# A change to a kernel

A Trainium2 kernel in Tile. Each change is traced through the code before it is run; then its result is given, and at the end why.

## The inputs

From the reference program:

~~~python
D_MODEL = 1024
BATCH = 1
SEQ = 1024
DEPTH = 1
MIX_WIDTH = D_MODEL
GMLP_WIDTH = MIX_WIDTH // 2
RWKV_WIDTH = MIX_WIDTH - GMLP_WIDTH
HEAD_DIM = 64
GMLP_HEADS = GMLP_WIDTH // HEAD_DIM
RWKV_HEADS = RWKV_WIDTH // HEAD_DIM
CHUNK = 128
DECAY_LORA = 32
ICLR_LORA = 32
GATE_LORA = 96
RWKV_PROJ = 3 * RWKV_WIDTH + DECAY_LORA + ICLR_LORA + GATE_LORA
IN_WIDTH = 2 * GMLP_WIDTH + RWKV_PROJ
N_GROUPS = 4
EXPERTS_PER_GROUP = 8
N_EXPERTS = N_GROUPS * EXPERTS_PER_GROUP
TOP_K = 2
EXPERT_HIDDEN = 512
MOE_BLOCK = 128
RMS_EPS = 1e-6
LN_EPS = 1e-5
GN_EPS = 64e-5
kernel_name = "hybrid_gmlp_rwkv7_hmoe_block"
~~~

The reference program's inputs, by name, type and shape:

~~~text
x: float32 [1, 1024, 1024]
c: float32 [1, 1024]
ada_w: float32 [1, 1024, 6144]
ada_b: float32 [1, 6144]
norm1_g: float32 [1, 1024]
w_in: float32 [1, 1024, 2720]
gmlp_ln_w: float32 [1, 512]
gmlp_ln_b: float32 [1, 512]
gmlp_ws: float32 [1, 8, 128, 128]
gmlp_bs: float32 [1, 8, 128]
rwkv_mu: float32 [1, 1696]
rwkv_w0: float32 [1, 512]
rwkv_w2: float32 [1, 32, 512]
rwkv_a0: float32 [1, 512]
rwkv_a2: float32 [1, 32, 512]
rwkv_g2: float32 [1, 96, 512]
rwkv_k_k: float32 [1, 512]
rwkv_k_a: float32 [1, 512]
rwkv_r_k: float32 [1, 8, 64]
rwkv_gn_w: float32 [1, 512]
rwkv_gn_b: float32 [1, 512]
w_out: float32 [1, 1024, 1024]
norm2_g: float32 [1, 1024]
router_group_w: float32 [1, 1024, 4]
router_group_b: float32 [1, 4]
router_expert_w: float32 [1, 1024, 32]
router_expert_b: float32 [1, 32]
moe_w_gate: float32 [1, 32, 1024, 512]
moe_w_up: float32 [1, 32, 1024, 512]
moe_w_down: float32 [1, 32, 512, 1024]
final_norm_g: float32 [1024]
~~~

## The kernel

This version passes the check below. Parts that the changes do not touch are left out, as marked.

~~~python
import math
from contextlib import ExitStack
import concourse.bass as bass
import concourse.tile as tile
from concourse import mybir
from concourse.masks import make_identity
from concourse._compat import with_exitstack
F32 = mybir.dt.float32
F32R = mybir.dt.float32r
I32 = mybir.dt.int32
AF = mybir.ActivationFunctionType
OP = mybir.AluOpType
AX = mybir.AxisListType
PSUM = bass.MemoryType.PSUM
DRAM = bass.MemoryType.DRAM
P = 128
D = 1024
S = 1024
KT = D // P
NT = S // P
GW = 512
HD = 64
C = 64
NC_ = S // C
NEXP = 32
NG = 4
EPG = 8
GATE = 96
FH = 512
CAP = 1024
KAPPA = math.exp(-0.5)
RMS_EPS = 1e-6
LN_EPS = 1e-5
GN_EPS = 64e-5
W_GR, W_SOLVE, W_CH = 1.0, 14.0, 0.8
@with_exitstack
def hybrid_block(ctx, tc, a, out, dbg=None):
# ... lines 38 to 40 left out
    const = ctx.enter_context(tc.tile_pool(name="const", bufs=1))
    dram = ctx.enter_context(tc.tile_pool(name="dram", bufs=1, space=DRAM))
    psmm = ctx.enter_context(tc.tile_pool(name="psmm", bufs=2, space=PSUM))
    pst = ctx.enter_context(tc.tile_pool(name="pst", bufs=2, space=PSUM))
    psc = ctx.enter_context(tc.tile_pool(name="psc", bufs=3, space=PSUM))
    psy = ctx.enter_context(tc.tile_pool(name="psy", bufs=1, space=PSUM))
    h2d = dram.tile([S + P, D], F32, name="h2d")
    accd = dram.tile([S + P, D], F32, name="accd")
    yd = [dram.tile([P, KT, S // 2], F32, name=f"yd{i}") for i in range(2)]
    xTd = dram.tile([P, KT, S // 2], F32, name="xTd")
    modd = dram.tile([4, D], F32, name="modd")
    tabd = dram.tile([NEXP * CAP, 2], I32, name="tabd")
    def mm512():
        return psmm.tile([P, 512], F32, name="mm")
    def c512():
        return psc.tile([P, 512], F32, name="pch")
    def t512():
        return pst.tile([P, 512], F32, name="tt")
    ident = const.tile([P, P], F32, name="ident")
    make_identity(nc, ident)
    ones = const.tile([P, P], F32, name="ones")
    nc.vector.memset(ones, 1.0)
    one11 = ones[0:1, 0:1]
    bones = const.tile([P, P], F32, name="bones")
# ... lines 65 to 67 left out
    hones = const.tile([P, 2], F32, name="hones")
# ... lines 69 to 71 left out
    sel = const.tile([P, 4], F32, name="sel")
# ... lines 73 to 75 left out
    up = const.tile([P, P], F32, name="up")
    nc.gpsimd.affine_select(out=up, in_=ones, pattern=[[1, P]], compare_op=OP.is_ge, fill=0.0,
                            base=0, channel_multiplier=-1)
    ups = const.tile([P, P], F32, name="ups")
    nc.gpsimd.affine_select(out=ups, in_=ones, pattern=[[1, P]], compare_op=OP.is_gt, fill=0.0,
                            base=0, channel_multiplier=-1)
    gmask = const.tile([P, P], F32, name="gmask")
# ... lines 83 to 86 left out
    ccol = const.tile([P, 8], F32, name="ccol")
    with tc.tile_pool(name="cr", bufs=1, side="right") as cr:
        crow = cr.tile([8, P], F32, name="crow")
# ... lines 90 to 93 left out
    VN = [("norm1_g", 8), ("rwkv_k_k", 4), ("rwkv_k_a", 4), ("rwkv_r_k", 4),
          ("rwkv_w0", 4), ("rwkv_a0", 4), ("rwkv_gn_w", 4), ("rwkv_gn_b", 4), ("gmlp_ln_w", 4), ("gmlp_ln_b", 4), ("mu", 12)]
    nrow = sum(n for _, n in VN) + 2
    vcol = const.tile([P, nrow], F32, name="vcol")
    vo = {}
    def col(name, i=0):
        j = vo[name] + i
        return vcol[:, j:j + 1]
    nhalf = const.tile([P, 16], F32, name="nhalf")
    nc.vector.memset(nhalf, -0.5)
    omm = const.tile([P, 14], F32, name="omm")
    negkk = const.tile([P, 4], F32, name="negkk")
    omka = const.tile([P, 4], F32, name="omka")
    def rsqrt_small(dst, src, scale, eps, n):
        nc.vector.tensor_scalar(dst, src, scale, eps, op0=OP.mult, op1=OP.add)
        nc.gpsimd.tensor_tensor(dst, dst, nhalf[:, :n], op=OP.pow)
    LW = const.tile([P, GW], F32, name="LW")
    LG = const.tile([GATE, GW], F32, name="LG")
    def small_loads():
        with tc.tile_pool(name="vr", bufs=1) as vr:
            rows = vr.tile([nrow, P], F32, name="rows")
# ... lines 115 to 136 left out
    A1 = const.tile([P, KT], F32, name="A1")
    sh1 = const.tile([P, KT], F32, name="sh1")
    R0 = 2 * GW
    HS = S // 2
    left, right = ExitStack(), ExitStack()
    hp = right.enter_context(tc.tile_pool(name="hp", side="right", bufs=1))
    wpool = right.enter_context(tc.tile_pool(name="wp", side="right", bufs=2))
    gp = right.enter_context(tc.tile_pool(name="gp", side="right", bufs=1))
    xp = right.enter_context(tc.tile_pool(name="xp", side="right", bufs=2))
    def ada_load(s, k, pool, bufs):
        aw = pool.tile([P, D], F32, name="aw", bufs=bufs)
        nc.sync.dma_start(aw, a["ada_w"][k * P:(k + 1) * P, s * D:(s + 1) * D])
        return aw
    def ada_section(s, pool, bufs, ahead=2):
        pm = psy.tile([P, 512], F32, name="py")
# ... lines 152 to 160 left out
        ab = pool.tile([P, 256], F32, name="ab", bufs=1)
        nc.scalar.dma_start(ab[0:P:32, :], a["ada_b"][:, s * D:(s + 1) * D].rearrange("o (j f) -> (o j) f", j=4))
        mr = pool.tile([P, 256], F32, name="mr", bufs=1)
# ... lines 164 to 172 left out
    def mod_cols(s, mr):
        pc = t512()
        for k in range(KT):
            nc.tensor.matmul(pc[:, k:k + 1], mr[:, (k % 2) * P:(k % 2) * P + P], sel[:, k // 2:k // 2 + 1],
                             start=True, stop=True)
        if s == 0:
            nc.vector.tensor_copy(sh1, pc[:, 0:8])
        else:
            nc.vector.scalar_tensor_tensor(A1, pc[:, 0:8], 1.0, vcol[:, vo["norm1_g"]:vo["norm1_g"] + 8],
                                           op0=OP.add, op1=OP.mult)
    def split(hi, lo, raw):
        nc.scalar.activation(hi, raw, AF.Copy)
        nc.vector.tensor_sub(lo, raw, hi.bitcast(F32))
    class Stream:
        def __init__(self):
            self.jobs, self.raws, self.parts = [], {}, {}
            self.nl = self.ns = 0
            self.eng = nc.gpsimd
        def add(self, src, fn, room=None):
            self.jobs.append((src, fn, room))
        def load(self, upto):
            while self.nl < min(upto, len(self.jobs)):
                src = self.jobs[self.nl][0]
                raw = wpool.tile([P, 512], F32, name="wraw", bufs=3)[:, 0:src.shape[1] * src.shape[2]]
                nc.sync.dma_start(raw.rearrange("p (k f) -> p k f", k=src.shape[1]), src)
                self.raws[self.nl] = raw
                self.nl += 1
        def split(self, upto):
            while self.ns < min(upto, len(self.jobs)):
                nk, n = self.jobs[self.ns][0].shape[1:]
                hi = wpool.tile([P, 512], F32R, name="whi", bufs=3)[:, 0:nk * n]
                lo = wpool.tile([P, 512], F32R, name="wlo", bufs=3)[:, 0:nk * n]
                raw = self.raws.pop(self.ns)
                nc.scalar.activation(hi, raw, AF.Copy)
                self.eng.tensor_tensor(lo, raw, hi.bitcast(F32), op=OP.subtract)
                self.parts[self.ns] = tuple(x_.rearrange("p (k f) -> p k f", k=nk) for x_ in (hi, lo))
                self.ns += 1
        def use(self, i):
            self.load(i + 3)
            self.split(i + 2)
            return self.jobs[i][1](*self.parts.pop(i))
    stream = Stream()
    def norm_x(xt):
        ss = xp.tile([P, 2], F32, name="ss", bufs=4)
        for i in range(2):
            nc.scalar.activation(mm512(), xt[:, i * 512:(i + 1) * 512], AF.Square, accum_out=ss[:, i:i + 1])
        nc.vector.tensor_add(ss[:, 0:1], ss[:, 0:1], ss[:, 1:2])
        rsqrt_small(ss[:, 0:1], ss[:, 0:1], 1.0 / D, RMS_EPS, 1)
        nc.vector.tensor_scalar(xt, xt, ss[:, 0:1], None, op0=OP.mult)
    def modulate(dst, src, k, eng):
        if eng is nc.scalar:
            nc.scalar.activation(dst, src, AF.Identity, bias=sh1[:, k:k + 1], scale=A1[:, k:k + 1])
        else:
            nc.vector.tensor_scalar(dst, src, A1[:, k:k + 1], sh1[:, k:k + 1], op0=OP.mult, op1=OP.add)
    H, Z, V = {}, {}, {}
    def new_h(hf):
        H[hf] = (hp.tile([P, KT, HS], F32R, name="hh"), hp.tile([P, KT, HS], F32R, name="hl"))
        return H[hf]
    def x_transposes():
        def load(t):
            xt = xp.tile([P, D], F32, name="aw", bufs=2)
            nc.sync.dma_start(xt, xv[4 + t])
            return xt
        xt = load(0)
        yield
        for t in range(4):
            norm_x(xt)
            yield
            xo = xp.tile([P, D], F32, name="aw", bufs=2).rearrange("p (k t) -> p k t", k=KT)
# ... lines 242 to 251 left out
    def make_h(hf):
        hh, hl = new_h(hf)
        for k in range(0, KT, 2):
            xk = xp.tile([P, D], F32, name="aw", bufs=2).rearrange("p (k t) -> p k t", k=2)
            nc.sync.dma_start(xk, xTd[:, k:k + 2, :])
            h_rows(hh, hl, xk, k, 2)
            yield 0.5
    def h_rows(hh, hl, xk, k0, n):
        for k in range(n):
            modulate(hh[:, k0 + k, :], xk[:, k, :], k0 + k, nc.scalar)
            modulate(xk[:, k, :], xk[:, k, :], k0 + k, nc.vector)
            nc.vector.tensor_sub(hl[:, k0 + k, :], xk[:, k, :], hh[:, k0 + k, :].bitcast(F32))
    def proj_jobs(hf, c0, done, m=P, room=None):
        box = {}
        def half(q, whi, wlo):
# ... lines 267 to 269 left out
            for kk in range(4):
                k = 4 * q + kk
                for j, (w_, h_) in enumerate(((whi, hh), (whi, hl), (wlo, hh))):
                    nc.tensor.matmul(box["ps"][0:m], w_[:, kk, :], h_[:, k, :], start=(k == 0 and j == 0),
                                     stop=(k == KT - 1 and j == 2))
                yield 0.65
            if q == 1:
                r_ = done(box["ps"])
                if r_ is not None:
                    yield from r_
        for q in range(2):
            stream.add(w_in[:, 4 * q:4 * q + 4, c0:c0 + m], lambda hi, lo, q=q: half(q, hi, lo),
                       room if q == 0 else None)
    carry = const.tile([P, 14], F32, name="carry")
    nc.gpsimd.memset(carry, 0.0)
    Sbd = []
    def shift_mix(ps, mi, out_t, rows=slice(0, P)):
        mz = ep.tile([P, HS + 1], F32, name="mz", bufs=1)
        mu_c = vcol[:, vo["mu"] + mi:vo["mu"] + mi + 1]
        nc.gpsimd.tensor_copy(mz[rows, 0:1], carry[rows, mi:mi + 1])
        nc.scalar.activation(mz[rows, 1:HS + 1], ps[rows], AF.Copy, scale=mu_c[rows])
        nc.vector.scalar_tensor_tensor(out_t[rows], ps[rows], omm[rows, mi:mi + 1], mz[rows, 0:HS],
                                       op0=OP.mult, op1=OP.add)
        nc.gpsimd.tensor_copy(carry[rows, mi:mi + 1], mz[rows, HS:HS + 1])
    def e2(tag="e2", bufs=6):
        return ep.tile([P, HS], F32, name=tag, bufs=bufs)
    def lora_jobs(hf):
        o = 64 * hf
        def doneA(ps):
            shift_mix(ps, 12, LZ, rows=slice(o, o + 64))
            nc.scalar.activation(LZ[o:o + 32, :], LZ[o:o + 32, :], AF.Tanh)
            if hf == 0:
                nc.gpsimd.tensor_copy(carry[64:128, 12:13], carry[0:64, 12:13])
        def doneB(ps):
            Z[hf, "G"] = zg = rp.tile([GATE, HS], F32, name="zg", bufs=2)
            shift_mix(ps, 13, zg, rows=slice(0, GATE))
            nc.scalar.activation(zg, zg, AF.Sigmoid)
        proj_jobs(hf, R0 + 1536 - o, doneA, 64 + o)
        proj_jobs(hf, R0 + 1600, doneB, GATE)
    live = [0]
    def rkv_jobs(hf, ct):
        for i in range(3):
            def done(ps, i=i):
                live[0] += 1
                zt = ep.tile([P, HS], F32, name="zv" if i == 2 else "zrk", bufs=4)
                shift_mix(ps, 4 * i + ct, zt)
                Z[hf, ct, i] = zt
            proj_jobs(hf, R0 + 512 * i + ct * P, done, room=lambda: live[0] < 6)
    def store_y(hf, k, src):
        nc.gpsimd.dma_start(yd[hf][:, k, :], src)
    U = {}
    def unit_prelude(hf, cp):
        cts = (2 * cp, 2 * cp + 1)
        X = U[hf, cp] = {"v": []}
        AR = X["AR"] = [rp.tile([P, 8, 2, C], F32, name="AR", bufs=4) for _ in cts]
        yb = X["yb"] = [rp.tile([P, HS], F32, name="yb", bufs=4) for _ in cts]
        nsq = X["nsq"] = rp.tile([P, 32], F32, name="nsq", bufs=2)
        PC = X["PC"] = rp.tile([P, 2, 8], F32, name="PC", bufs=2)
# ... lines 328 to 331 left out
        for l, ct in enumerate(cts):
            cs = slice(ct * P, (ct + 1) * P)
            while (hf, ct, 2) not in Z:
                yield (hf, ct, 2)
            r_, k_, v_ = [Z.pop((hf, ct, i)) for i in range(3)]
# ... lines 337 to 351 left out
            Pi = ep.tile([P, 8, C + 1], F32, name="Pi", bufs=1)
# ... lines 353 to 365 left out
            kb = ep.tile([P, 8, 2, C], F32, name="kb", bufs=2)
# ... lines 367 to 385 left out
    def group_norm(hf, cp, X, py, w):
        cts = (2 * cp, 2 * cp + 1)
        yn = ec.tile([P, 8, HD], F32, name="yn", bufs=1)
        nc.scalar.activation(yn, py.rearrange("p a l (h d) -> p (a l h) d", h=2), AF.Copy)
        st = ec.tile([P, 8, 6], F32, name="gst", bufs=2)
        mv = ec.tile([P, 8, 2], F32, name="gmv", bufs=2)
        rv = ec.tile([P, 8], F32, name="grv", bufs=2)
# ... lines 393 to 412 left out
        for l, ct in enumerate(cts):
            cs = slice(ct * P, (ct + 1) * P)
            yt = ec.tile([P, 256], F32, name="yt", bufs=2)
# ... lines 416 to 424 left out
    def rwkv_unit(hf, cp):
        cts = (2 * cp, 2 * cp + 1)
        X = U.pop((hf, cp))
        AR, kbs, nsq, PC = X["AR"], X["kb"], X["nsq"], X["PC"]
        VU = rp.tile([P, 8, 256], F32, name="VU")
        KB = [rp.tile([P, 8, P], F32, name="KB", bufs=2) for _ in cts]
        GM = rp.tile([P, 32, P], F32, name="GM")
# ... lines 432 to 467 left out
        AY = ec.tile([P, 32, 32], F32, name="AY", bufs=1)
        Tq = ec.tile([64, 32, 32], F32, name="Tq", bufs=1)
        tmp = ec.tile([64, 256], F32, name="tmpq", bufs=1)
# ... lines 471 to 507 left out
        def akv(c):
            pr = c512()
            for l, h, r, o in heads:
                nc.tensor.matmul(pr[64:128, o], GM[0:64, l * 16 + 2 * c + h, 0:64], VU[0:64, c, o], start=(l + h == 0),
                                 stop=(c + hf == 0), skip_group_check=True)
            return pr
        pr = akv(0)
        py = None
        for c in range(8):
# ... lines 517 to 524 left out
            R = ec.tile([P, 256], F32, name="R", bufs=2)
            nc.vector.tensor_copy(R[64:128, :], pr[64:128, 0:256])
            if c % 4 == 0:
                py = psy.tile([P, 512], F32, name="py").rearrange("p (a l f) -> p a l f", a=2, l=2)
            t0 = (c % 2) * 64
            if not first:
                for l, h, r, o in heads:
                    nc.tensor.matmul(py[t0:t0 + 64, (c % 4) // 2, l, r], AR[l][:, c, 1, :], S_old[l][:, r],
                                     start=(c % 4 < 2 and l + h == 0), stop=False, skip_group_check=True)
            yield W_CH
            pu = c512()
# ... lines 536 to 541 left out
            if cg < NC_ - 1:
                pS = c512()
                for l, h, r, o in heads:
                    nc.tensor.matmul(pS[r, o], KB[l][:, c, r], VU[:, c, o], start=True, stop=True)
                for l, h, r, o in heads:
                    if first:
                        nc.vector.tensor_copy(S_new[l][r, r], pS[r, o])
                    else:
                        nc.vector.scalar_tensor_tensor(S_new[l][r, r], S_old[l][r, r], PC[r, l, c:c + 1], pS[r, o],
                                                       op0=OP.mult, op1=OP.add)
            for l, h, r, o in heads:
                nc.tensor.matmul(py[t0:t0 + 64, (c % 4) // 2, l, r], GM[:, l * 16 + 2 * c + h, 64:128], VU[:, c, o],
                                 start=(first and l + h == 0), stop=True, skip_group_check=True)
            if c % 4 == 3:
                bg.append(group_norm(hf, cp, X, py, c // 4))
                next(bg[-1])
            yield W_CH
    O = {}
    Mrun = const.tile([P, NEXP], F32, name="Mrun")
    ebase = const.tile([P, NEXP], F32, name="ebase")
    desc = const.tile([P, EPG], F32, name="desc")
    tokid = const.tile([P, NT], I32, name="tokid")
    tokp1 = const.tile([P, NT], F32, name="tokp1")
    def outproj_setup():
        op = O["op"] = right.enter_context(tc.tile_pool(name="op", bufs=1, side="right"))
        nc.vector.memset(Mrun, 0.0)
        nc.gpsimd.iota(ebase, pattern=[[CAP, NEXP]], base=0, channel_multiplier=0, allow_small_or_imprecise_dtypes=True)
        nc.gpsimd.iota(desc, pattern=[[-1, EPG]], base=EPG, channel_multiplier=0, allow_small_or_imprecise_dtypes=True)
        nc.gpsimd.iota(tokid, pattern=[[P, NT]], base=0, channel_multiplier=1)
        nc.gpsimd.iota(tokp1, pattern=[[P, NT]], base=1, channel_multiplier=1, allow_small_or_imprecise_dtypes=True)
        slotno = O["slotno"] = op.tile([P, P], F32, name="slotno")
        nc.gpsimd.iota(slotno, pattern=[[1, P]], base=0, channel_multiplier=0, allow_small_or_imprecise_dtypes=True)
        for nm, shape in (("gate1", [P, D]), ("A2", [P, D]), ("sh2", [P, D]), ("RW", [P, KT, NG + NEXP]), ("RB", [P, NG + NEXP])):
            O[nm] = op.tile(shape, F32, name=nm)
        nc.gpsimd.dma_start(O["RW"][:, :, 0:NG], a["router_group_w"].rearrange("(p k) f -> p k f", k=KT))
        nc.gpsimd.dma_start(O["RW"][:, :, NG:], a["router_expert_w"].rearrange("(p k) f -> p k f", k=KT))
        nc.gpsimd.dma_start(O["RB"][:, 0:NG], a["router_group_b"].to_broadcast([P, NG]))
        nc.gpsimd.dma_start(O["RB"][:, NG:], a["router_expert_b"].to_broadcast([P, NEXP]))
        n2g = op.tile([P, D], F32, name="x1", bufs=4)
        nc.gpsimd.dma_start(n2g, a["norm2_g"].to_broadcast([P, D]))
        for i_, nm in enumerate(("gate1", "sh2", "A2")):
            nc.gpsimd.dma_start(O[nm], modd[i_:i_ + 1, :].to_broadcast([P, D]))
        nc.vector.scalar_tensor_tensor(O["A2"], O["A2"], 1.0, n2g, op0=OP.add, op1=OP.mult)
    wov = a["w_out"].rearrange("(k p) f -> p k f", p=P)
    def y_split(t, yh, yl, yr):
        nc.scalar.dma_start(yr, yd[t // 4][:, :, (t % 4) * P:(t % 4 + 1) * P])
        nc.scalar.activation(yh, yr, AF.Copy)
        nc.vector.tensor_sub(yl, yr, yh.bitcast(F32))
    def outproj_a():
        op = O["op"]
        yh, yl = new_h("y")
        x1s = []
        for t in range(4):
            ts_ = slice(t * P, (t + 1) * P)
            y_split(t, yh[:, :, ts_], yl[:, :, ts_], xp.tile([P, D], F32, name="aw", bufs=2).rearrange("p (k t) -> p k t", k=KT))
            x1 = op.tile([P, D], F32, name="x1", bufs=4)
            nc.scalar.dma_start(x1, xv[t])
            x1s.append(x1)
            yield 0.5
        box = {}
        def part(cg, q, wh, wl):
            if q == 0:
                box["pz"] = [mm512() for _ in range(2)]
            pz = box["pz"]
            cs = slice(cg * 256, cg * 256 + 256)
            for t in range(4):
                ts_ = slice(t * P, (t + 1) * P)
                o = pz[t // 2][:, (t % 2) * 256:(t % 2) * 256 + 256]
                for kk in range(2):
                    k = 2 * q + kk
                    for j, (h_, w_) in enumerate(((yh, wh), (yh, wl), (yl, wh))):
                        nc.tensor.matmul(o, h_[:, k, ts_], w_[:, kk, :], start=(t % 2 == 0 and k == 0 and j == 0),
                                         stop=(k == KT - 1 and j == 2), skip_group_check=True)
                yield 0.65
            if q < 3:
                return
            gy = op.tile([P, 4, 256], F32, name="gy")
            for i in range(2):
                nc.vector.tensor_tensor(gy[:, 2 * i:2 * i + 2, :], pz[i].rearrange("p (t f) -> p t f", t=2),
                                        O["gate1"][:, cs].unsqueeze(1).to_broadcast([P, 2, 256]), op=OP.mult)
            for t in range(4):
                nc.gpsimd.tensor_tensor(x1s[t][:, cs], x1s[t][:, cs], gy[:, t, :], op=OP.add)
            yield 0.1
        n0 = len(stream.jobs)
        for cg in range(4):
            for q in range(4):
                stream.add(wov[:, 2 * q:2 * q + 2, cg * 256:(cg + 1) * 256], lambda hi, lo, cg=cg, q=q: part(cg, q, hi, lo))
        for i in range(n0, len(stream.jobs)):
            yield from stream.use(i)
        O["x1"] = x1s
    def outproj_b():
        op, ow = O["op"], O["ow"]
        O["tab"] = psy.tile([P, 512], F32, name="py")[:, 0:2 * NEXP]
        yh, yl = new_h("y2")
        for t in range(4):
            ts_ = slice(t * P, (t + 1) * P)
            y_split(4 + t, yh[:, :, ts_], yl[:, :, ts_], xp.tile([P, D], F32, name="aw", bufs=2).rearrange("p (k t) -> p k t", k=KT))
        n0 = len(stream.jobs)
        box = {}
        def part(pair, nh, k, wh, wl):
            if k == 0:
                box["po"] = [mm512() for _ in range(2)]
                if nh == 0:
                    box["x1"] = []
                    box["ss"] = [T([P, 2], "ss2") for _ in range(2)]
                    for i in range(2):
                        x1 = op.tile([P, D], F32, name="x1", bufs=4)
                        nc.scalar.dma_start(x1, xv[4 + 2 * pair + i])
                        box["x1"].append(x1)
            for i in range(2):
                ts_ = slice((2 * pair + i) * P, (2 * pair + i + 1) * P)
                for j, (y_, w_) in enumerate(((yh, wh), (yh, wl), (yl, wh))):
                    nc.tensor.matmul(box["po"][i], y_[:, k, ts_], w_[:, 0, :], start=(k == 0 and j == 0),
                                     stop=(k == KT - 1 and j == 2))
                yield 0.65
            if k < KT - 1:
                return
            ns = slice(nh * 512, nh * 512 + 512)
            gy = op.tile([P, 4, 256], F32, name="gy")
            for i in range(2):
                g_ = gy[:, 2 * i:2 * i + 2, :].rearrange("p a f -> p (a f)")
                nc.vector.tensor_tensor(g_, box["po"][i], O["gate1"][:, ns], op=OP.mult)
                nc.vector.tensor_tensor(box["x1"][i][:, ns], box["x1"][i][:, ns], g_, op=OP.add)
                nc.scalar.activation(g_, box["x1"][i][:, ns], AF.Square, accum_out=box["ss"][i][:, nh:nh + 1])
            yield 0.1
        for pair in range(2):
            for nh in range(2):
                for k in range(KT):
                    stream.add(wov[:, k:k + 1, nh * 512:(nh + 1) * 512],
                               lambda hi, lo, pair=pair, nh=nh, k=k: part(pair, nh, k, hi, lo))
        def tail(t, x1, ss=None):
            h2 = ow.tile([P, D], F32, name="h2", bufs=4)
            second_norm(t, x1, h2, ss)
            for _ in range(6):
                yield
            L = yield from logits(h2, xp.tile([P, D], F32, name="aw", bufs=2))
            yield
            route(t, L)
        stream.eng = nc.vector
        queue = [tail(t, x1) for t, x1 in enumerate(O["x1"])]
        active = []
        def advance():
            if queue and len(active) < 3:
                active.append(queue.pop(0))
            for g in list(active):
                if next(g, "end") == "end":
                    active.remove(g)
        for i in range(n0, len(stream.jobs)):
            advance()
            if (i - n0) % 4 == 3:
                O["extra"]()
            yield from stream.use(i)
            if (i - n0) % 16 == 15:
                queue += [tail(4 + 2 * ((i - n0) // 16) + i_, box["x1"][i_], box["ss"][i_]) for i_ in range(2)]
        while queue or active:
            advance()
    def T(shape, nm, dt=F32):
        return O["op"].tile(shape, dt, name=nm, bufs=2)
    def second_norm(t, x1, h2, ss=None):
        ts_ = slice(t * P, (t + 1) * P)
        tmp = O["ow"].tile([P, D], F32, name="h2n", bufs=1)
        s2 = T([P, 1], "s2")
        if ss is None:
            nc.scalar.activation(tmp, x1, AF.Square, accum_out=s2)
        else:
            nc.vector.tensor_add(s2, ss[:, 0:1], ss[:, 1:2])
        r2 = T([P, 1], "r2")
        rsqrt_small(r2, s2, 1.0 / D, RMS_EPS, 1)
        nc.vector.scalar_tensor_tensor(tmp, x1, r2, O["A2"], op0=OP.mult, op1=OP.mult)
        perm = lambda v: v.rearrange("t (p k) -> t p k", k=KT)
        nc.vector.tensor_tensor(h2.rearrange("t (k p) -> t p k", k=KT), perm(tmp), perm(O["sh2"]), op=OP.add)
        nc.sync.dma_start(h2d[ts_, :], h2)
        nc.sync.dma_start(accd[ts_, :], x1)
    def logits(h2, h2T):
        h2T = h2T.rearrange("p (k t) -> p k t", k=KT)
        for g in range(2):
            pt = t512()
            for i in range(4):
                k = 4 * g + i
                nc.tensor.transpose(pt[:, i * P:(i + 1) * P], h2[:, k * P:(k + 1) * P], ident)
            nc.scalar.activation(h2T[:, 4 * g:4 * g + 4, :].rearrange("p k t -> p (k t)"), pt, AF.Copy)
        yield
        pl = t512()
        for k in range(KT):
            nc.tensor.matmul(pl[:, 0:NG + NEXP], h2T[:, k, :], O["RW"][:, k, :], start=(k == 0), stop=(k == KT - 1))
        L = T([P, NG + NEXP], "L")
        nc.vector.tensor_tensor(L, pl[:, 0:NG + NEXP], O["RB"], op=OP.add)
        return L
    ents = const.tile([P, NT, 2, 2], I32, name="ents")
    slis = const.tile([P, NT, 2], I32, name="slis")
    scatters = []
    def route(t, L):
        def first_max(xin, n, nm):
            m_ = T([P, 1], nm + "m")
            nc.vector.tensor_reduce(m_, xin, axis=AX.X, op=OP.max)
            q_ = T([P, n], nm + "q")
            nc.vector.scalar_tensor_tensor(q_, xin, m_, desc[:, EPG - n:EPG], op0=OP.is_equal, op1=OP.mult)
            b_ = T([P, 1], nm + "b")
            nc.vector.tensor_reduce(b_, q_, axis=AX.X, op=OP.max)
            nc.vector.tensor_scalar(q_, q_, b_, None, op0=OP.is_equal)
            return m_, q_
        gm, og = first_max(L[:, 0:NG], NG, "g")
        se = T([P, NG, EPG], "se")
        nc.vector.tensor_tensor(se, L[:, NG:].rearrange("p (g e) -> p g e", g=NG),
                                og.unsqueeze(2).to_broadcast([P, NG, EPG]), op=OP.mult)
        sl = T([P, EPG], "sl")
        nc.vector.tensor_reduce(sl, se.rearrange("p g e -> p e g"), axis=AX.X, op=OP.add)
        m1, o1 = first_max(sl, EPG, "a")
        s2l = T([P, EPG], "s2l")
        nc.vector.scalar_tensor_tensor(s2l, o1, -1e30, sl, op0=OP.mult, op1=OP.add)
        m2, o2 = first_max(s2l, EPG, "c")
        M = T([P, 2, NG, EPG], "M")
        for j, o_ in enumerate((o1, o2)):
            nc.vector.tensor_tensor(M[:, j], og.unsqueeze(2).to_broadcast([P, NG, EPG]),
                                    o_.unsqueeze(1).to_broadcast([P, NG, EPG]), op=OP.mult)
        M = M.rearrange("p j g e -> p j (g e)")
        Mc = T([P, NEXP], "Mc")
        nc.vector.tensor_add(Mc, M[:, 0], M[:, 1])
        pp = t512()
        nc.tensor.matmul(pp[:, 0:NEXP], ups, Mc, start=True, stop=False)
        nc.tensor.matmul(pp[:, 0:NEXP], ones, Mrun, start=False, stop=True)
        nc.vector.tensor_add(Mrun, Mrun, Mc)
        ngm = T([P, 1], "ngm")
        nc.vector.tensor_scalar(ngm, gm, -1.0, None, op0=OP.mult)
        eg = T([P, NG], "eg")
        sg = T([P, 1], "sg")
        nc.scalar.activation(eg, L[:, 0:NG], AF.Exp, bias=ngm, accum_out=sg)
        nm1 = T([P, 1], "nm1")
        nc.vector.tensor_scalar(nm1, m1, -1.0, None, op0=OP.mult)
        e2_ = T([P, 1], "e2_")
        nc.scalar.activation(e2_, m2, AF.Exp, bias=nm1)
        rk = T([P, 2], "rk")
        oh = O["ow"].tile([P, 2, P], F32, name="oh", bufs=2)
        for j in range(2):
            jk = T([P, NEXP], "jk")
            nc.vector.scalar_tensor_tensor(jk, M[:, j], 1.0, pp[:, 0:NEXP], op0=OP.mult, op1=OP.mult,
                                           accum_out=rk[:, j:j + 1])
            nc.vector.tensor_scalar(oh[:, j], O["slotno"], rk[:, j:j + 1], None, op0=OP.is_equal)
        val = O["ow"].tile([P, 2, 2, NEXP], F32, name="val", bufs=2)
        nc.vector.tensor_scalar(val[:, :, 0, :], M, tokp1[:, t:t + 1], None, op0=OP.mult)
        den = T([P, 1], "den")
        nc.vector.scalar_tensor_tensor(den, e2_, 1.0, sg, op0=OP.add, op1=OP.mult)
        ent = ents[:, t]
        entf = ent.bitcast(F32)
        nc.vector.reciprocal(entf[:, 0, 1:2], den)
        nc.vector.tensor_tensor(entf[:, 1, 1:2], entf[:, 0, 1:2], e2_, op=OP.mult)
        nc.vector.tensor_tensor(val[:, :, 1, :], M, entf[:, :, 1:2].to_broadcast([P, 2, NEXP]), op=OP.mult)
        for j in range(2):
            nc.tensor.matmul(O["tab"], oh[:, j], val[:, j].rearrange("p a e -> p (a e)"), start=(t + j == 0),
                             stop=(t == NT - 1 and j == 1), skip_group_check=True)
        nc.vector.tensor_copy(ent[:, :, 0], tokid[:, t:t + 1].to_broadcast([P, 2]))
        slf = T([P, 2], "slf")
        for j in range(2):
            jk = T([P, NEXP], "jk")
            nc.vector.scalar_tensor_tensor(jk, M[:, j], 1.0, ebase, op0=OP.mult, op1=OP.mult, accum_out=slf[:, j:j + 1])
        sli = slis[:, t]
        nc.vector.tensor_tensor(sli, slf, rk, op=OP.add)
        for j in range(2):
            scatters.append(lambda j=j: nc.gpsimd.indirect_dma_start(
                out=tabd, out_offset=bass.IndirectOffsetOnAxis(ap=sli[:, j:j + 1], axis=0), in_=ent[:, j, :], in_offset=None))
    WT = gp.tile([P, 8, P], F32, name="WT")
    bsb = gp.tile([P, 4, P], F32, name="bsb")
    def gmlp_consts():
        for h in range(8):
            nc.scalar.dma_start(bsb[64 * (h % 2):64 * (h % 2) + 64, h // 2, :], a["gmlp_bs"][h:h + 1, :].to_broadcast([64, P]))
        for g in range(2):
            pt = mm512()
            wr = xp.tile([P, D], F32, name="aw", bufs=2)[:, 0:512].rearrange("p (h s) -> p h s", h=4)
            nc.scalar.dma_start(wr, a["gmlp_ws"][4 * g:4 * g + 4].rearrange("h t s -> t h s"))
            for i in range(4):
                nc.tensor.transpose(pt[:, i * P:(i + 1) * P], wr[:, i, :], ident)
            nc.vector.tensor_tensor(WT[:, 4 * g:4 * g + 4, :], pt.rearrange("p (a f) -> p a f", a=4),
                                    up.unsqueeze(1).to_broadcast([P, 4, P]), op=OP.mult)
            yield 0.5
        pt = mm512()
        for h in range(8):
            nc.tensor.matmul(pt[64 * (h % 2):64 * (h % 2) + 64, (h // 2) * P:(h // 2 + 1) * P], ones[:, 0:64], WT[:, h, :],
                             start=True, stop=True)
        for i in range(4):
            nc.vector.scalar_tensor_tensor(bsb[:, i, :], pt[:, i * P:(i + 1) * P], col("gmlp_ln_b", i), bsb[:, i, :],
                                           op0=OP.mult, op1=OP.add)
    def v_jobs(hf):
        box = {}
        def part(cg, q, wh, wl):
            hh, hl = H[hf]
            if q == 0:
                box["pz"] = [mm512() for _ in range(2)]
                if cg == 0:
                    V[hf] = gp.tile([P, 4, GW], F32, name="v")
            pz, v = box["pz"], V[hf]
            for t in range(4):
                ts_ = slice(t * P, (t + 1) * P)
                o = pz[t // 2][:, (t % 2) * 256:(t % 2) * 256 + 256]
                for kk in range(2):
                    k = 2 * q + kk
                    for j, (h_, w_) in enumerate(((hh, wh), (hh, wl), (hl, wh))):
                        nc.tensor.matmul(o, h_[:, k, ts_], w_[:, kk, :], start=(t % 2 == 0 and k == 0 and j == 0),
                                         stop=(k == KT - 1 and j == 2), skip_group_check=True)
                yield 0.65
            if q < 3:
                return
            for t in range(4):
                nc.scalar.activation(v[:, t, cg * 256:(cg + 1) * 256], pz[t // 2][:, (t % 2) * 256:(t % 2) * 256 + 256],
                                     AF.Gelu_apprx_tanh)
            if cg == 0:
                return
            for t in range(4):
                st = gp.tile([P, 6], F32, name="lst", bufs=2)
                mv = gp.tile([P, 2], F32, name="lmv", bufs=2)
                rv = gp.tile([P, 1], F32, name="lrv", bufs=2)
                nc.vector.bn_stats(st, v[:, t, :])
                nc.vector.bn_aggr(mv, st)
                rsqrt_small(rv, mv[:, 1:2], 1.0, LN_EPS, 1)
                nc.vector.tensor_scalar(v[:, t, :], v[:, t, :], mv[:, 0:1], rv, op0=OP.subtract, op1=OP.mult)
        for cg in range(2):
            for q in range(4):
                stream.add(w_in[:, 2 * q:2 * q + 2, GW + cg * 256:GW + (cg + 1) * 256],
                           lambda hi, lo, cg=cg, q=q: part(cg, q, hi, lo))
    def u_jobs(hf):
        for i in range(4):
            def done(ps, i=i):
                v = V[hf]
                u = gp.tile([P, HS], F32, name="u", bufs=1)
                nc.scalar.activation(u, ps, AF.Gelu_apprx_tanh)
                px = mm512()
                for t in range(4):
                    for hh_ in range(2):
                        h = 2 * i + hh_
                        nc.tensor.matmul(px[64 * hh_:64 * hh_ + 64, t * P:(t + 1) * P], v[:, t, h * HD:(h + 1) * HD],
                                         WT[:, h, :], start=True, stop=True)
                    yield 0.3
                mx = gp.tile([P, 4, P], F32, name="mx", bufs=1)
                nc.vector.scalar_tensor_tensor(mx, px.rearrange("p (a f) -> p a f", a=4), col("gmlp_ln_w", i),
                                               bsb[:, i, :].unsqueeze(1).to_broadcast([P, 4, P]), op0=OP.mult, op1=OP.add)
                nc.gpsimd.tensor_tensor(u, u, mx.rearrange("p a f -> p (a f)"), op=OP.mult)
                store_y(hf, i, u)
            proj_jobs(hf, i * P, done)
    with tc.tile_pool(name="xs", bufs=1, side="right") as xs:
        xT = xs.tile([P, KT, HS], F32, name="xT")
        secs = [ada_section(sec, xs, 10, 8) for sec in range(2)]
        next(secs[0])
        small_loads()
        for t in range(4):
            xt = xs.tile([P, D], F32, name="xt", bufs=4)
            nc.scalar.dma_start(xt, xv[t])
            norm_x(xt)
            for g in range(2):
                pt = c512()
                for i in range(4):
                    k = 4 * g + i
                    nc.tensor.transpose(pt[:, i * P:(i + 1) * P], xt[:, k * P:(k + 1) * P], ident)
                nc.scalar.activation(xT[:, 4 * g:4 * g + 4, t * P:(t + 1) * P], pt.rearrange("p (k t) -> p k t", k=4), AF.Copy)
            for _ in range(2):
                next(secs[0], None)
        for s_ in secs:
            for _ in s_:
                pass
        tabi = xs.tile([P, 256, 2], I32, name="tabi")
        nc.gpsimd.memset(tabi, 0)
        nc.gpsimd.iota(tabi.rearrange("p (a b) c -> p a b c", a=2)[:, :, :, 0], pattern=[[0, 2], [1, P]], base=S,
                       channel_multiplier=0)
        nc.gpsimd.dma_start(tabd.rearrange("(p n) c -> p n c", p=P), tabi)
        zt_ = xs.tile([P, D], F32, name="zt_")
        nc.gpsimd.memset(zt_, 0.0)
        nc.gpsimd.dma_start(h2d[S:S + P, :], zt_)
        nc.gpsimd.dma_start(accd[S:S + P, :], zt_)
        hh, hl = new_h(0)
        h_rows(hh, hl, xT, 0, KT)
    rp = left.enter_context(tc.tile_pool(name="rp", bufs=1))
    ec = left.enter_context(tc.tile_pool(name="ec", bufs=1))
    ep_ = tc.tile_pool(name="ep", bufs=2, side="right")
    ep = ep_.__enter__()
    LZ = rp.tile([P, HS], F32, name="LZ")
    pong = [rp.tile([P, P], F32, name=f"Sp{l}") for l in range(2)]
    Sbd = [[pong[ct % 2], rp.tile([P, P], F32, name=f"Sbd{ct}")] for ct in range(4)]
# ... lines 917 to 919 left out
    def at_mark(fn):
        marks.append((len(stream.jobs), fn))
    for hf in range(2):
        if hf:
            at_mark(lambda: make_h(1))
        lora_jobs(hf)
        for ct in range(4):
            rkv_jobs(hf, ct)
            if ct == 1 and hf == 0:
                at_mark(gmlp_consts)
        v_jobs(hf)
        u_jobs(hf)
    def filler():
        xts = x_transposes()
        for i, (_, _, room) in enumerate(stream.jobs):
            if i >= 16:
                next(xts, None)
            for m, fn in marks:
                if m == i:
                    yield from fn()
            while room is not None and not room():
                yield None
            yield from stream.use(i)
        while not late:
            yield None
        ep_.__exit__(None, None, None)
        outproj_setup()
        yield from outproj_a()
        while "ow" not in O:
            yield None
        yield from outproj_b()
    late = []
    fill = filler()
    bg = []
    def step_bg(pre):
        for g in list(bg):
            if next(g, "end") == "end":
                bg.remove(g)
        if pre is not None:
            next(pre, None)
    def finish(pre):
        for key in pre:
            while key is not None and key not in Z:
                assert next(fill) is not None
    def drive(main, X, pre):
        credit = 0.0
        for w in main:
            credit += w
            while credit > 0:
                f = next(fill, None)
                if f is None:
                    break
                credit -= f
            step_bg(pre if "bg" in X else None)
        if pre is not None:
            finish(pre)
    units = [(hf, cp) for hf in range(2) for cp in range(2)]
    finish(unit_prelude(0, 0))
    for i, (hf, cp) in enumerate(units):
        drive(rwkv_unit(hf, cp), U[hf, cp], unit_prelude(*units[i + 1]) if i < 3 else None)
    while bg:
        next(fill, None)
        step_bg(None)
    left.close()
    mraw_ = tc.tile_pool(name="mraw", bufs=7)
    mraw = mraw_.__enter__()
# ... lines 986 to 988 left out
    def load_raw(src):
        raw = mraw.tile([P, 2048], F32, name="mraw")
        nc.sync.dma_start(raw.rearrange("p (k f) -> p k f", k=src.shape[1]), src)
        return raw
    gu_chunks = lambda gv, uv: [v[:, 4 * q:4 * q + 4, :] for q in range(2) for v in (gv, uv)]
    d_chunks = lambda dv: [dv[:, 2 * q:2 * q + 2, :] for q in range(2)]
    early = []
    first = gu_chunks(gview[0], uview[0]) + gu_chunks(gview[1], uview[1])[:3]
    O["extra"] = lambda: early.append(load_raw(first[len(early)])) if len(early) < len(first) else None
    ow_ = tc.tile_pool(name="ow", bufs=1)
    O["ow"] = ow_.__enter__()
    for n, _ in enumerate(fill):
        pass
    ow_.__exit__(None, None, None)
    right.close()
    dsp = ctx.enter_context(tc.tile_pool(name="dsp", bufs=1, side="right"))
    gate2 = dsp.tile([P, D], F32, name="gate2")
    nc.scalar.dma_start(gate2, modd[3:4, :].to_broadcast([P, D]))
    fing = dsp.tile([P, D], F32, name="fing")
    nc.scalar.dma_start(fing, a["final_norm_g"].to_broadcast([P, D]))
    mx_ = ExitStack()
    mhp = mx_.enter_context(tc.tile_pool(name="mhi", bufs=10))
    mlp = mx_.enter_context(tc.tile_pool(name="mlo", bufs=10))
    mxp = mx_.enter_context(tc.tile_pool(name="mx", bufs=2))
    class Expert:
        def __init__(self, ix, wt):
            self.ix, self.wt = ix, wt
        def gather(self):
            self.xg = mxp.tile([P, D], F32, name="xg")
            nc.gpsimd.indirect_dma_start(out=self.xg, out_offset=None, in_=h2d,
                                         in_offset=bass.IndirectOffsetOnAxis(ap=self.ix, axis=0))
        def operand(self):
            self.xh = mxp.tile([P, KT, P], F32R, name="xh")
            self.xl = mxp.tile([P, KT, P], F32R, name="xl")
            for g in range(2):
                pt = t512()
                for i in range(4):
                    k = 4 * g + i
                    nc.tensor.transpose(pt[:, i * P:(i + 1) * P], self.xg[:, k * P:(k + 1) * P], ident)
                gs = slice(4 * g, 4 * g + 4)
                p3 = pt.rearrange("p (k t) -> p k t", k=4)
                nc.scalar.activation(self.xh[:, gs, :], p3, AF.Copy)
                nc.vector.tensor_sub(self.xl[:, gs, :], p3, self.xh[:, gs, :].bitcast(F32))
        def gate_up(self, wq):
            ps = [mm512(), mm512()]
            for q in range(2):
                for n in range(4):
                    i = n // 2
                    wh, wl = (w_.rearrange("p (k f) -> p k f", k=2) for w_ in wq.get())
                    for kk in range(2):
                        k = 4 * q + 2 * (n % 2) + kk
                        for j, (x_, w_) in enumerate(((self.xh, wh), (self.xh, wl), (self.xl, wh))):
                            nc.tensor.matmul(ps[i], x_[:, k, :], w_[:, kk, :], start=(k == 0 and j == 0),
                                             stop=(k == KT - 1 and j == 2))
            self.sg = mxp.tile([P, FH], F32, name="sg_")
            nc.scalar.activation(self.sg, ps[0], AF.Silu)
            sp = mxp.tile([P, FH], F32, name="sp_")
# ... lines 1046 to 1048 left out
        def act(self):
            pt = t512()
            for i in range(4):
                nc.tensor.transpose(pt[:, i * P:(i + 1) * P], self.sg[:, i * P:(i + 1) * P], ident)
            self.ah = mxp.tile([P, 4, P], F32R, name="ah")
            self.al = mxp.tile([P, 4, P], F32R, name="al")
            p3 = pt.rearrange("p (k t) -> p k t", k=4)
            nc.scalar.activation(self.ah, p3, AF.Copy)
            nc.vector.tensor_sub(self.al, p3, self.ah.bitcast(F32))
        def down(self, wq):
            po = [c512(), c512()]
            for k in range(4):
                wh, wl = wq.get()
                for nh in range(2):
                    ns = slice(nh * 512, nh * 512 + 512)
                    for j, (x_, w_) in enumerate(((self.ah, wh), (self.ah, wl), (self.al, wh))):
                        nc.tensor.matmul(po[nh], x_[:, k, :], w_[:, ns], start=(k == 0 and j == 0),
                                         stop=(k == 3 and j == 2))
            yo = mxp.tile([P, D], F32, name="yo")
            for nh in range(2):
# ... lines 1069 to 1072 left out
    class Weights:
        def __init__(self, chunks, raws=(), ahead=6):
            self.chunks, self.raws, self.parts, self.ahead = chunks, list(raws), [], ahead
            self.ns = self.nu = 0
        def prepare(self, ahead):
            while self.ns < min(self.nu + ahead, 2 * len(self.chunks)):
                c = self.ns // 2
                while len(self.raws) < min(c + 6, len(self.chunks)):
                    self.raws.append(load_raw(self.chunks[len(self.raws)]))
                src = self.raws[c][:, (self.ns % 2) * 1024:(self.ns % 2) * 1024 + 1024]
                hi = mhp.tile([P, 1024], F32R, name="mhi")
                nc.scalar.activation(hi, src, AF.Copy)
                lo = mlp.tile([P, 1024], F32R, name="mlo")
# ... lines 1086 to 1091 left out
        def get(self):
            self.prepare(self.ahead)
            self.nu += 1
            return self.parts[self.nu - 1]
    dyn = lambda v, i: v[bass.ds(i, 1)].rearrange("e p k f -> (e p) k f")
    at = lambda v, e: v[e] if isinstance(e, int) else dyn(v, e)
    wq = Weights(gu_chunks(gview[0], uview[0]) + gu_chunks(gview[1], uview[1]), early)
    idx = dsp.tile([P, NEXP], I32, name="idx")
    wgt = dsp.tile([P, NEXP], F32, name="wgt")
    OVM = 15
    ovt = dsp.tile([1, 3, OVM], I32, name="ovt")
    novt = dsp.tile([1, 1], I32, name="novt")
    padno = dsp.tile([P, 1], F32, name="padno")
    nc.gpsimd.iota(padno, pattern=[[0, 1]], base=S + 1, channel_multiplier=1, allow_small_or_imprecise_dtypes=True)
    with tc.tile_pool(name="tp", bufs=1) as tp:
        pad = tp.tile([P, NEXP], F32, name="pad")
# ... lines 1108 to 1116 left out
        cnt = tp.tile([1, NEXP], F32, name="cnt")
        nc.vector.tensor_copy(cnt, pc[0:1, 0:NEXP])
        thr = tp.tile([1, NEXP, 7], F32, name="thr")
        nc.gpsimd.iota(thr, pattern=[[0, NEXP], [P, 7]], base=P, channel_multiplier=0, allow_small_or_imprecise_dtypes=True)
        nc.vector.tensor_tensor(thr, cnt.unsqueeze(2).to_broadcast([1, NEXP, 7]), thr, op=OP.is_gt)
        nb = tp.tile([1, NEXP], F32, name="nb")
        nc.vector.tensor_reduce(nb, thr, axis=AX.X, op=OP.add)
        en = tp.tile([1, NEXP], F32, name="en")
        nc.vector.tensor_tensor_scan(en, ones[0:1, 0:NEXP], nb, 0.0, op0=OP.mult, op1=OP.add)
        ii = tp.tile([1, OVM, NEXP], F32, name="ii")
        nc.gpsimd.iota(ii, pattern=[[1, OVM], [0, NEXP]], base=0, channel_multiplier=0, allow_small_or_imprecise_dtypes=True)
        le = tp.tile([1, OVM, NEXP], F32, name="le")
        nc.vector.tensor_tensor(le, en.unsqueeze(1).to_broadcast([1, OVM, NEXP]), ii, op=OP.is_le)
        ov = tp.tile([1, 3, OVM], F32, name="ov")
# ... lines 1131 to 1141 left out
    def further(i, eng):
        ei = nc.values_load(ovt[0:1, 0, i], min_val=0, max_val=NEXP - 1)
        bi = nc.values_load(ovt[0:1, 2, i], min_val=0, max_val=NEXP * 8 - 1)
        te = mxp.tile([P, 2], I32, name="te")
        eng.dma_start(te, tabd.rearrange("(b s) c -> b s c", s=P)[bass.ds(bi, 1)].rearrange("b s c -> (b s) c"))
        return ei, Expert(te[:, 0:1], te.bitcast(F32)[:, 1:2])
    for e in range(1, NEXP):
        if e > 1:
# ... lines 1150 to 1152 left out
    for e in range(NEXP + 1):
        b = blocks[e]
        b.gate_up(wq)
        if e + 2 < len(blocks):
            blocks[e + 2].gather()
        if scatters:
            scatters.pop(0)()
        elif len(blocks) == NEXP:
            ei0, last = further(slice(0, 1), nc.scalar)
            blocks.append(last)
# ... lines 1163 to 1180 left out
    with tc.tile_pool(name="fp", bufs=3) as fp:
        for t in range(NT):
            ts_ = slice(t * P, (t + 1) * P)
            xt = fp.tile([P, D], F32, name="xf")
            nc.sync.dma_start(xt, accd[ts_, :])
            jk = fp.tile([P, D], F32, name="jkf")
            s2 = fp.tile([P, 1], F32, name="s2f")
            nc.scalar.activation(jk, xt, AF.Square, accum_out=s2)
            r2 = fp.tile([P, 1], F32, name="r2f")
# ... lines 1190 to 1192 left out
_INS = ['x', 'c', 'ada_w', 'ada_b', 'norm1_g', 'w_in', 'gmlp_ln_w', 'gmlp_ln_b', 'gmlp_ws', 'gmlp_bs',
# ... lines 1194 to 1196 left out
_SHAPES = {'x': (1024, 1024), 'gmlp_ws': (8, 128, 128), 'gmlp_bs': (8, 128), 'ada_w': (1024, 6144),
# ... lines 1198 to 1201 left out
def kernel(**inputs):
    import numpy as _np
    import concourse.bacc as _bacc
    import concourse.tile as _tile
    from concourse import mybir as _mybir
    from concourse.bass_utils import run_bass_kernel_spmd as _run
    nc = _bacc.Bacc("TRN2", target_bir_lowering=False, num_devices=1)
    arrays, args = {}, {}
    for name in _INS:
# ... lines 1211 to 1213 left out
        args[name] = nc.dram_tensor(f"in_{name}_dram", v.shape, _mybir.dt.from_np(v.dtype), kind="ExternalInput").ap()
    o = nc.dram_tensor("out_0_dram", (S, D), _mybir.dt.float32, kind="ExternalOutput").ap()
    with _tile.TileContext(nc) as tc:
        hybrid_block(tc, args, o)
    r = _run(nc, [arrays], core_ids=[0])
    return r.results[0]["out_0_dram"].reshape(1, S, D)
~~~

## The check

Each version is built for the chip and then run in the instruction-level simulator with its race detector on. The run must end, and the outputs must be finite and agree with the reference within bounds. A version can fail by a data race, a semaphore race, a deadlock, NaN or inf, wrong values, a read of memory that it has not written, or a refusal by the build. The simulator fills memory that was never written with NaN and refuses most reads of bytes that still belong to an earlier tile. Tile gives a tile its slot at its first write; tiles of one tag take their slots in the order in which the code first writes them, while other ready work may be reordered; a deadlock over slots is found when the kernel is built. The race detector takes semaphore waits and drains, with what follows from them, as order. Queue order serves between TensorE's matmuls and transposes, except in the row-tile case below; on another engine it does not order a compute instruction's write after an earlier compute instruction's read, whatever the distance. It also counts as data races, when nothing orders them, two engines on one PSUM bank and 32-partition quadrant, reads included; two matmuls from different row tiles of one tiling mode into one bank and quadrant; and two Pool instructions in which different Q7 cores both read or both write the same 16 partitions, the cores being counted from each operand's start partition. A wait on an engine's compute instruction covers its earlier compute instructions. Most reads of SBUF or PSUM bytes last written under another tensor's name are refused, padding included.

## Change 1, to the kernel above

~~~diff
--- before.py
+++ after.py
@@ -676,12 +676,12 @@
                 yield
             L = yield from logits(h2, xp.tile([P, D], F32, name="aw", bufs=2))
             yield
-            route(t, L)
+            yield from route(t, L)
         stream.eng = nc.vector
         queue = [tail(t, x1) for t, x1 in enumerate(O["x1"])]
         active = []
         def advance():
-            if queue and len(active) < 3:
+            if queue and len(active) < 4:
                 active.append(queue.pop(0))
             for g in list(active):
                 if next(g, "end") == "end":
@@ -696,7 +696,7 @@
         while queue or active:
             advance()
     def T(shape, nm, dt=F32):
-        return O["op"].tile(shape, dt, name=nm, bufs=2)
+        return O["op"].tile(shape, dt, name=nm, bufs=4)
     def second_norm(t, x1, h2, ss=None):
         ts_ = slice(t * P, (t + 1) * P)
         tmp = O["ow"].tile([P, D], F32, name="h2n", bufs=1)
@@ -757,6 +757,8 @@
         M = M.rearrange("p j g e -> p j (g e)")
         Mc = T([P, NEXP], "Mc")
         nc.vector.tensor_add(Mc, M[:, 0], M[:, 1])
+        yield
+        yield
         pp = t512()
         nc.tensor.matmul(pp[:, 0:NEXP], ups, Mc, start=True, stop=False)
         nc.tensor.matmul(pp[:, 0:NEXP], ones, Mrun, start=False, stop=True)
@@ -771,7 +773,7 @@
         e2_ = T([P, 1], "e2_")
         nc.scalar.activation(e2_, m2, AF.Exp, bias=nm1)
         rk = T([P, 2], "rk")
-        oh = O["ow"].tile([P, 2, P], F32, name="oh", bufs=2)
+        oh = O["ow"].tile([P, 2, P], F32, name="oh", bufs=3)
         for j in range(2):
             jk = T([P, NEXP], "jk")
             nc.vector.scalar_tensor_tensor(jk, M[:, j], 1.0, pp[:, 0:NEXP], op0=OP.mult, op1=OP.mult,
~~~

### Trace

1. Hunks in order.
 - `tail`: `route(t, L)` becomes `yield from route(t, L)`.
 - `advance`: at most four tails active instead of three. This touches tags h2, aw, x1, L and PSUM tag tt.
 - `T`: every T tag of pool op goes from two slots to four.
 - `route`: two bare `yield`s after `Mc`, before `pp`.
 - `oh` in pool ow goes from two slots to three.

2. Does `route` still run? With `yield` it is a generator whose body runs only when iterated. Its one printed call is the changed one, and it iterates. `advance` compares `next(g, "end")` with "end"; a bare yield gives None, so the tail stays active until its real end. Closed.

3. Schedule by hand. Steps of a tail:
 - Step 1 is `second_norm`, and the six yields end steps 1 to 6.
 - Step 7 is the transposes.
 - Step 8 makes L.
 - Step 9 runs route up to `Mc`.
 - Step 10 is empty.
 - Step 11 is the rest.

 Tails 0 to 3 start at advances 1 to 4. Tail 0 ends in advance 11, after that advance's append test, so tail 4 can start at 12 at the earliest. It is only queued after job index 15, that is after advance 16, so it starts at 17 and tail 5 at 18. Tails 6 and 7 are queued after job 31 and drained by `while queue or active`. Starts are always on distinct advances, and older tails are stepped first.

4. Can a T tag wait on itself? L of tail 0 lives over advances 8 to 11, and tails 1, 2 and 3 write L at 9, 10 and 11. That is four tiles in four slots; tail 4's L comes at 24, after tail 0's last read. gm, am, cm, M and Mc live over steps 9 to 11, so at most three overlap. jk is written four times per route, all after the yields with no yield between, each last used before its slot is needed again. ss2 is created four times in all. No first write precedes, in code order, the last access of the tile four before it.

5. The other slot counts under four tails:
 - h2 has four slots; it is written in step 1 and last read in step 7. Tail 4 starts after tail 0 has ended.
 - h2n has one slot and is used within step 1 only.
 - aw has two slots: in `logits` it is written in step 7 and read in step 8. At advance 8 tail 0 reads its aw before tail 1 writes the next, and a middle pair behaves the same.
 - oh and val are made and consumed in step 11 alone, so neither three nor two slots can stall.
 - tt: each `pt`, `pl` and `pp` is filled and read without a yield between. `pp` is first written after the new yields, so it holds no slot across them.

6. x1 has four slots: n2g, then x1s[0..3], then the pair tiles. Pair 0's DMAs at job 0 take the slots of x1s[0] and x1s[1]; x1s[1] is last read at advance 2. That lies later in code, on tails that start at 1 and 2, and those starts are not moved by the diff. Its readers depend neither on pair 0's data nor on a slot or a first write that comes behind pair 0's DMAs, so they are other ready work that the scheduler may place ahead. Pair 1 at job 16 wants x1s[2] and x1s[3]. Tail 3 now starts at 4, so their reads precede it in code. Closed.

7. Running state. `Mrun` is read by `ones, Mrun` and then updated by `tensor_add(Mrun, Mrun, Mc)`, both after the yields within one step, so no other tail comes between. Tails finish in order of t: 0 at advance 11, 1 at 12. Counts stay the same. `O["tab"]` starts with `t + j == 0`, tail 0's first, and stops at t = 7, the last. The tab tile has its own psy bank; `pp` goes to a tt bank, so `start` there clears no tab bits.

8. `scatters` closes over `sli` and `ent` of each route frame; these are views of const tiles, appended in the same order. All sixteen exist once the final `while` ends.

9. Space. One set of T tags, padded to 32 bytes: L 160, se 128, sl 32, s2l 32, M 256, Mc 128, jk 128, and twenty small ones 640, giving 1504. Two more sets are 3008, and oh adds 1024. During `outproj_b`, in bytes: const 8384, hp 32768, wp 18432, gp 18624, xp 10368, op 40608, mraw 57344, ow 24576, total 211104. The Trainium skill's SBUF page gives about 208 KiB usable, leaving about 1,700.

10. op is also entered while rp and ec may stand. Printed rp is 66944 and printed ec 15936; with const, hp, wp, gp, xp and op that makes 212064, leaving about 800. Lines of `rwkv_unit`, `group_norm` and `unit_prelude` are left out and may hold further tiles, so this total cannot be formed. It is a residual risk, not a finding.

11. Weighing: no ordering, slot cycle or value fault follows from the printed lines. The riskiest new access is L and M held across yields with four tails; `bufs=4` in `T` closes it. The forecast is a pass, with lack of space as the main doubt.

Verdict before the run: it passes the check (chance of passing: 83 in 100).

### Result

The version passed the check.

## Why change 1 passed

A near version deadlocked:

~~~text
DeadlockException: Deadlock detected!
Tile mraw_7930 (needed by I-7931, InstDMACopy from kernel.py::991) is waiting for a slot of tag 'mraw' (without tag= or offset=, a tile's tag is its name) of pool 'mraw' (bufs=7); all of that tag's slots are held by mraw_6643, mraw_6789, mraw_7124, mraw_7174, mraw_7261, mraw_7359, mraw_7556.
Tile aw_6707 (needed by I-6713, InstActivation from kernel.py::722) is waiting for a slot of tag 'aw' (without tag= or offset=, a tile's tag is its name) of pool 'xp' (bufs=2); all of that tag's slots are held by aw_6681, aw_6694.
[cut]
~~~

From that version to this one:

~~~diff
--- before.py
+++ after.py
@@ -677,10 +677,10 @@
             L = yield from logits(h2, xp.tile([P, D], F32, name="aw", bufs=2))
             yield
-            route(t, L)
+            yield from route(t, L)
         stream.eng = nc.vector
         queue = [tail(t, x1) for t, x1 in enumerate(O["x1"])]
         active = []
         def advance():
-            while queue and len(active) < 4:
+            if queue and len(active) < 4:
                 active.append(queue.pop(0))
             for g in list(active):
@@ -758,4 +758,6 @@
         Mc = T([P, NEXP], "Mc")
         nc.vector.tensor_add(Mc, M[:, 0], M[:, 1])
+        yield
+        yield
         pp = t512()
         nc.tensor.matmul(pp[:, 0:NEXP], ups, Mc, start=True, stop=False)
~~~

The place most easily broken is the transposed copy in `logits`. Tag `aw` of pool `xp` has `bufs=2`, and each tail writes one such tile, yields, and only then reads it in the `pl` matmuls. `if queue and len(active) < 4:` admits one tail per `advance`, so tails sit one step apart. At advance 8, tail 0, stepped first, reads its `aw` before tail 1 writes the next. Each `aw` is therefore released, in code order, before the slots run short.

The near version had `while queue and len(active) < 4:`. It admitted four tails at once, so all four reached the transposes in the same `advance`, and four `aw` tiles were written in code before the first `pl`. The message fits this: `aw_6707`, needed by an InstActivation, waits while `aw_6681` and `aw_6694` hold both slots.

The cycle likely closes through tag `tt`, also two slots. Tail 0's `pl` is first written after the `pt` tiles of later tails, whose evacuation needs `aw`. The `mraw` line is likely a consequence.

The deciding rule, from the check's text, is that tiles of one tag are first written in code order; the slot counts come from the code. The near version gave no program, so nothing reached a chip, and the pass here settles nothing about one.

The trace in hindsight. The forecast was right. Step 5 decided it: "at advance 8 tail 0 reads its aw before tail 1 writes the next", which rests on step 3's distinct starts and is the order the near version lost. Step 11 named L and M as the riskiest new access and space as the main doubt; the near run stuck on `aw`, so its ranking missed the sharper place although step 5 had closed it. The sums recount: 211104 and about 1,700 left, 212064 and about 800 left. Step 10 rested on left-out lines; the pass settles that space sufficed, and that step 6's reordering of `x1` accesses caused no deadlock.

To carry over. When a change lets more generators run at once, check whether they start staggered or in lockstep. For each tag held across a yield, compare its slots with the tiles written in code before the first one's last read.
